# A change to a kernel

A Trainium2 kernel in raw Bass. Each change is traced through the code before it is run; then its result is given, and at the end why.

## The inputs

From the reference program:

~~~python
D_MODEL = 1024
BATCH = 1
SEQ = 256
DEPTH = 2
D_FF = 2816
CONV_K = 4
SSM_EXPAND = 2
SSM_INNER = SSM_EXPAND * D_MODEL
SSM_HEAD_DIM = 64
SSM_HEADS = SSM_INNER // SSM_HEAD_DIM
SSM_GROUPS = 4
SSM_STATE = 128
SSM_CONV_DIM = SSM_INNER + 2 * SSM_GROUPS * SSM_STATE
SSM_CHUNK = 128
DN_HEADS = 8
DN_HEAD_K = 128
DN_HEAD_V = 128
DN_K_DIM = DN_HEADS * DN_HEAD_K
DN_V_DIM = DN_HEADS * DN_HEAD_V
DN_CONV_DIM = 2 * DN_K_DIM + DN_V_DIM
DN_CHUNK = 64
IN_SPLIT_SIZES = (SSM_INNER, SSM_CONV_DIM, SSM_HEADS,
                  DN_CONV_DIM, DN_V_DIM, DN_HEADS, DN_HEADS,
                  D_MODEL, D_MODEL)
IN_DIM = sum(IN_SPLIT_SIZES)
EPS = 1e-6
CHUNK = 64
RET_HEADS = 4
RET_QK_DIM = 256
RET_V_DIM = 512
RET_QK_W = RET_HEADS * RET_QK_DIM
RET_V_W = RET_HEADS * RET_V_DIM
ROPE_THETA = 10000.0
CONV_CH = D_MODEL
CONV_WIDTH = 31
MEM_LEN = 256
X_HEADS = 4
X_HEAD_DIM = D_MODEL // X_HEADS
FFN_DIM = 2816
FFN_CONV_WIDTH = 3
IN_W = sum(IN_SPLITS)
RMS_EPS = 1e-6
def setup_inputs(seed=0):
    out = dict(first_inputs(seed))
    for name, value in second_inputs(seed + 1).items():
        if name != "x":
            out[name + "_2"] = value
    return out
def setup_inputs(seed=0):
    import zlib
    import numpy as np
    out = dict(_drawn_inputs(seed))
    spreads = {}
    factors = {'ssm_norm': 2.739,
     'dn_norm': 4.633,
     'ffn2_norm': 3.786,
     'b_gate_2': 8.0,
     'ret_gn_g_2': 6.023,
     'conv_ln_g_2': 5.057,
     'conv_ln_b_2': 5.543,
     'b_conv_out_2': 3.311,
     'norm_xattn_g_2': 8.0,
     'norm_mem_g_2': 8.0,
     'norm_ffn_g_2': 2.771,
     'ffn_dw_b_2': 4.072,
     'norm_final_g_2': 2.834}
    for name, (base, spread) in spreads.items():
        noise = np.random.default_rng([zlib.crc32(name.encode()), seed]).standard_normal(out[name].shape)
        drawn = base * np.exp(spread * noise) if base else spread * noise
        out[name] = __import__('jax').numpy.asarray(drawn.astype(out[name].dtype))
    for name, factor in factors.items():
        out[name] = (out[name] * factor).astype(out[name].dtype)
    return out
~~~

## The kernel

This version passes the check below. Parts that the changes do not touch are left out, as marked.

~~~python
from contextlib import ExitStack
from itertools import islice
import numpy as np
import concourse.bass as bass
from concourse import mybir
F32 = mybir.dt.float32
I32 = mybir.dt.int32
BF16 = mybir.dt.bfloat16
ACT = mybir.ActivationFunctionType
ALU = mybir.AluOpType
AX = mybir.AxisListType
P = 128
S = 256
NT = S // P
# ... lines 15 to 24 left out
EPS = 1e-6
LN_EPS = 1e-5
SSM_HEADS, SSM_P, SSM_GROUPS = 32, 64, 4
SSM_TILES = SSM_HEADS * SSM_P // P
DN_HEADS = 8
# ... lines 30 to 32 left out
BASE = 32
BLOCKS = P // BASE
HALF_P = P // 2
UNITS = DN_HEADS * NT
# ... lines 37 to 41 left out
LN_EXP, SILU_TANH, EXP_TANH = "natural_log_exp_and_others", "silu_and_others", "exp_and_others"
# ... lines 43 to 66 left out
        seen = {"act": 0, "dve": 0}
# ... lines 68 to 73 left out
    def filled(self, *key):
        return self.at[key] + 1
    def read(self, *key):
        return self.nth[key]
    def bank(self, *key):
        return self.banks[self.at[key] % len(self.banks)]
def many(L, name, n, reader, first=0):
    return [((L, name, i), reader) for i in range(first, first + n)]
# ... lines 82 to 86 left out
class Sems:
    def __init__(self, ctx, nc):
        self.nc, self.all = nc, []
        def sem(name):
            self.all.append(ctx.enter_context(nc.semaphore(name)))
            return self.all[-1]
# ... lines 93 to 108 left out
        self.chain_done = sem("chain_done")
        self.chain_read_act = sem("chain_read_act")
        self.chain_read_dve = sem("chain_read_dve")
# ... lines 112 to 118 left out
        self.act_step = sem("act_step")
        self.dve_step = sem("dve_step")
# ... lines 121 to 124 left out
        self.qkv_ready = sem("qkv_ready")
        self.z_tanh = sem("z_tanh")
        self.y_summed = sem("y_summed")
        self.small_by_dve = sem("small_by_dve")
# ... lines 129 to 131 left out
        self.scales_ready = sem("scales_ready")
        self.decay_ready = sem("decay_ready")
        self.mix_ready = sem("mix_ready")
        self.y_gated = sem("y_gated")
        self.squares_ready = sem("squares_ready")
# ... lines 137 to 142 stand in the diff
        self.o_gated = sem("o_gated")
        self.diag_ready = sem("diag_ready")
        self.diag_turned = sem("diag_turned")
# ... lines 146 to 149 left out
        self.beta_stored = sem("beta_stored")
        self.beta_loaded = sem("beta_loaded")
# ... lines 152 to 181 left out
        self.nc.gpsimd.sem_clear(range(first, first + n))
        self.nc.all_engine_barrier()
# ... lines 184 to 191 stand in the diff
def upto(L, name, n):
    return sum((PER1 if i < DEPTH else PER2).get(name, 0) for i in range(L)) + n
class Seen(dict):
    def up(self, name):
        self[name] = self.get(name, 0) + 1
        return self[name]
# ... lines 198 to 203 left out
        self.e, self.sems, self.banks, self.seen = e, sems, banks, Seen()
class Tensor:
    def __init__(self, e, sems, banks, ring, xT, ones, sums, raw):
        self.e, self.sems, self.banks, self.ring, self.xT, self.ones, self.sums = e, sems, banks, ring, xT, ones, sums
# ... lines 208 to 223 left out
    def open_chain(self, *key):
        j = CHAIN.at[key]
        assert j == self.next_chain, (key, CHAIN.order[self.next_chain])
        self.next_chain += 1
        n = len(CHAIN.banks)
        if j >= n:
            before, reader = CHAIN.order[j - n]
            if reader == "act":
                self.e.wait_ge(self.sems.chain_read_act, CHAIN.read(*before))
            else:
                self.e.wait_ge(self.sems.chain_read_dve, CHAIN.read(*before))
        return self.banks[CHAIN.bank(*key)]
# ... lines 236 to 251 left out
        ins = self.e.matmul(out, lhsT, rhs, start=start, stop=stop)
# ... lines 253 to 257 left out
        bank = self.open_bulk(*key)
# ... lines 259 to 274 left out
        bank = self.open_bulk(*key)
# ... lines 276 to 281 left out
        e, sems = self.e, self.sems
# ... lines 283 to 304 left out
        ins = product(X, 3, lambda g: s(3, g), "T3", False, last)
# ... lines 306 to 309 left out
        ins = product(Y, 0, lambda g: a(3, g), "T4", False, last)
# ... lines 311 to 313 left out
        e, sems = self.e, self.sems
# ... lines 315 to 330 left out
    def by_seven(self, L, name, n, sums, norm=None, by_token=False, opens=True):
        e, sems = self.e, self.sems
        where = by_sums(self.xT, sums.tx)
        made = {"T1": 1, "T2": 2, "T3": 3, "T4": 4}
        def ready(what, g):
            if what in ("B11", "B21"):
                e.wait_ge(sems.x_ready, scaled(norm) + g + 1 + (GROUPS if what == "B21" else 0))
            elif g == 0 and what in made:
                e.wait_ge(sems.tx_by_dve, TOKENS_FROM[L, name] + made[what])
        for i in range(n) if isinstance(n, int) else n:
            X, Y = self.open_bulk(L, name, (i, 0)), self.open_bulk(L, name, (i, 1))
            if opens and norm is not None and i < OPENING[norm]:
                self.opening((X[:, 0:S], Y[:, 0:S]), (True, True), norm, i > 0)
                if i == 0 and norm in (0, CLOSE1 + 1):
                    self.square_sums(norm)
                continue
            new = norm is not None and i == (OPENING[norm] if opens else 0)
            self.seven(sums, FAST_FROM[L, name] + i, range(GROUPS), X, Y, lambda what, g: where[what](g), True, True,
                       ready if new else None, new, by_token)
    def feed_out(self, L, name, feed_name, hid):
        e, sems, th = self.e, self.sems, self.sums.th
# ... lines 352 to 374 left out
        e, sems = self.e, self.sems
        bank = self.open_chain("ss", n)
# ... lines 377 to 385 left out
        e, sems = self.e, self.sems
# ... lines 387 to 421 left out
def bulk_jobs():
    spec = []
    for L in range(DEPTH):
        spec += both(L, "ffn1", KF) + both(L, "down1", PAIRS)
# ... lines 426 to 432 stand in the diff
        spec += both(L, "c_in", 8) + both(L, "q", 4) + both(L, "k", 4) + both(L, "v", 8)
        spec += both(L, "g", 8) + both(L, "gates", 8)
        spec += many(L, "kx", 4, "act") + [((L, "vx", (0, t)), "act") for t in range(NT)]
# ... lines 436 to 440 left out
def chain_jobs():
    ss = lambda n: [(("ss", n), "act")]
    spec = ss(0)
    for L in range(DEPTH):
        spec += ss(3 * L + 1)
        spec += [((L, "small", 0), "dve")]
# ... lines 447 to 453 stand in the diff
        for p in range(STEPS):
            if p < 16:
                spec += [((L, "y", p), "dve")]
            if p + 3 < 16:
# ... lines 458 to 465 stand in the diff
        spec += many(L, "o", 4, "act") + many(L, "o_norm", 4, "act")
# ... lines 467 to 471 left out
    for L in range(DEPTH, 2 * DEPTH):
        spec += many(L, "scores", 2, "dve")
        for hd in range(RET_HEADS):
# ... lines 475 to 483 left out
CHAIN = Jobs(chain_jobs(), (4, 5, 6, 7))
# ... lines 485 to 490 left out
def multiply_fast(L, name, at, chunks, parts, tokens, state=[0, 0], opening=0):
# ... lines 492 to 525 left out
    def __init__(self, arena, s, tx, c, th=None):
# ... lines 527 to 540 left out
class First:
    def __init__(self, arena, small):
        self.at = 0
        self.arena = arena
        take = self.take
        self.qkv = take(24 * S).rearrange("p (t n) -> p t n", n=S)
        self.xbc = take(24 * S).rearrange("p (t n) -> p t n", n=S)
        self.z_s = take(16 * S).rearrange("p (t n) -> p t n", n=S)
        self.z_d = take(8 * S).rearrange("p (t n) -> p t n", n=S)
        self.gate_s = take(8 * S).rearrange("p (t n) -> p t n", n=S)
        self.gate_d = take(8 * S).rearrange("p (t n) -> p t n", n=S)
# ... lines 552 to 562 left out
        self.seven_x = Seven(arena, sums_at, sums_at + 4096, sums_at + 6144)
# ... lines 564 to 574 left out
        self.dec = unit(take(16 * P))
# ... lines 576 to 579 left out
        self.sq = take(4 * S).rearrange("p (s n) -> p s n", s=2)
        self.sq_d = self.inv.rearrange("p h t n -> p (h t n)").rearrange("p (s n) -> p s n", s=4)
# ... lines 582 to 584 left out
        self.q_sq = self.z_s[:, 8:16, :].rearrange("p (i t) n -> p i t n", t=2)
# ... lines 586 to 604 left out
        def sm(n):
            nonlocal at
            at += n
            return small[:, at - n:at]
# ... lines 609 to 611 left out
        self.acs = sm(NT * NSM).rearrange("p (t n) -> p t n", n=NSM)
        self.aex = sm(NSM)
        self.suf = sm(8)
# ... lines 615 to 620 stand in the diff
        self.beta_t = sm(P)
        self.beta_b = sm(BASE)
        self.both_gains = sm(KD)
# ... lines 624 to 630 left out
    e, sems, seen, bk = a.e, a.sems, a.seen, a.banks
# ... lines 632 to 657 left out
    e.activation(m.rstd, m.rstd, ACT.Exp, scale=-0.5).then_inc(sems.rstd_ready, 1)
    e.wait_ge(sems.rstd_ready, seen.up("rstd_ready"))
def norm_by_dve(v, m, n, gain):
    e, sems = v.e, v.sems
# ... lines 662 to 665 left out
    e, sems = v.e, v.sems
# ... lines 667 to 686 left out
    e, sems, seen, bk = v.e, v.sems, v.seen, v.banks
# ... lines 688 to 694 left out
            e.wait_ge(sems.dve_step, seen["dve_step"])
# ... lines 696 to 706 left out
                    e.wait_ge(sems.dve_step, seen["dve_step"])
# ... lines 708 to 713 left out
def part_by_act(a, seven, L, name, i, before=None):
    e, sems = a.e, a.sems
# ... lines 716 to 721 left out
def opened_by_dve(v, m, L, name, low, high, i=0, rstd=None):
    e, sems, bk = v.e, v.sems, v.banks
# ... lines 724 to 727 left out
    e, sems, bk = v.e, v.sems, v.banks
# ... lines 729 to 732 left out
    e, sems, seen = a.e, a.sems, a.seen
# ... lines 734 to 744 left out
    e, sems, c = v.e, v.sems, FAST[f]
# ... lines 746 to 757 left out
    e, sems, c = g.e, g.sems, FAST[f]
# ... lines 759 to 773 left out
    e, sems = v.e, v.sems
# ... lines 775 to 781 left out
def join(v, seven, L, name, i, high=None, in_place=False, to=None):
    e, sems, seen, bk = v.e, v.sems, v.seen, v.banks
# ... lines 784 to 790 left out
    e.wait_ge(sems.dve_step, seen.up("dve_step"))
# ... lines 792 to 797 left out
        e.wait_ge(sems.dve_step, seen["dve_step"] + 1)
# ... lines 799 to 801 left out
    e.wait_ge(sems.dve_step, seen["dve_step"])
    e.tensor_tensor(quarter[:, 0, 1, :], quarter[:, 0, 1, :], Y[:, 2, :], ALU.add).then_inc(sems.bulk_read_dve, 1)
    seen.up("dve_step")
def ffn_by_dve(v, L, job, m, ring, opened=False):
    e, sems = v.e, v.sems
# ... lines 807 to 821 left out
def down_by_dve(v, m, L, name, n, scale, ring, ahead=0):
    e, sems, seen = v.e, v.sems, v.seen
# ... lines 824 to 838 left out
                            e.wait_ge(sems.dve_step, seen["dve_step"])
# ... lines 840 to 846 left out
    e, sems = g.e, g.sems
# ... lines 848 to 859 left out
def first_act(a, m, m2, L, par):
    e, sems, seen, bk = a.e, a.sems, a.seen, a.banks
# ... lines 862 to 874 left out
    e.wait_ge(sems.small_by_dve, upto(L, "small_by_dve", 1))
    e.activation(m.tmp[:, 1], m.tmp[:, 1], ACT.Exp).then_inc(sems.small_by_act, 1)
    seen.up("small_by_act")
    e.wait_ge(sems.small_by_dve, upto(L, "small_by_dve", 2))
    e.activation(m.tmp[:, 3], m.tmp[:, 2], ACT.Ln).then_inc(sems.small_by_act, 1)
    seen.up("small_by_act")
    e.wait_ge(sems.small_by_dve, upto(L, "small_by_dve", 3))
# ... lines 882 to 884 left out
    def conv_in(n):
        name, i = CONV1[n]
        dst = m.xbc if name == "xbc" else m.qkv
        if n < 2 or name == "xbc" and i in BY_SEVEN:
# ... lines 889 to 894 left out
            for kk in range(2):
                t = 2 * n + kk
                ins = e.activation(dst[:, t, :], m.pad[:, n % 2, kk, 3:3 + S], ACT.Identity, scale=col("xbc_w", 4 * t + 3),
                                   bias=col("xbc_b", t))
# ... lines 899 to 906 left out
        for kk in range(2):
            t = 2 * i + kk
            w = col("xbc_w" if name == "xbc" else "qkv_w", 4 * t + 3)
            bias = col("xbc_b", t) if name == "xbc" else 0.0
# ... lines 911 to 919 left out
            e.wait_ge(sems.qkv_ready, upto(L, "qkv_ready", i - 1))
# ... lines 921 to 923 left out
        e.wait_ge(sems.bulk_done, BULK.filled(L, "z_s", i))
        b = bk[BULK.bank(L, "z_s", i)]
        if i >= 2:
            e.wait_ge(sems.bulk_read_dve, BULK.read(L, "z_s", i - 2))
        e.activation(m.z_th[:, i % 2], b.rearrange("p (t n) -> p t n", n=S), ACT.Tanh, scale=0.5).then_inc(sems.z_tanh, 1)
        seen.up("z_tanh")
    def decay(p):
        e.wait_ge(sems.chain_read_dve, CHAIN.read(L, "seg", p))
        e.activation(m.seg[:, p % 3], m.seg[:, p % 3], ACT.Exp).then_inc(sems.decay_ready, 1)
# ... lines 933 to 938 left out
    e.preload_act_table_set(EXP_TANH)
    e.wait_ge(sems.chain_read_dve, CHAIN.read(L, "cum", 0))
    e.activation(m.suf, m.suf, ACT.Exp).then_inc(sems.act_step, 1)
# ... lines 942 to 955 stand in the diff
            z_tanh(i)
# ... lines 957 to 962 left out
        if p % 4 == 0 and p:
            g = p // 4 - 1
            e.wait_ge(sems.y_gated, upto(L, "y_gated", p))
# ... lines 966 to 969 left out
        if p % 4 == 2 and p > 4:
            g = p // 4 - 1
            e.wait_ge(sems.chain_done, CHAIN.filled(L, "y_norm", g))
            e.activation(m.rn_s[:, g, :], bk[CHAIN.bank(L, "y_norm", g)][:, 0:S], ACT.Copy).then_inc(sems.chain_read_act, 1)
    conv_tanh(11)
    e.preload_act_table_set(LN_EXP)
    e.wait_ge(sems.chain_read_act, CHAIN.read(L, "y_norm", SSM_GROUPS - 1))
    e.activation(m.rn_s, m.rn_s, ACT.Ln, scale=1.0 / 512, bias=EPS).then_inc(sems.act_step, 1)
    e.wait_ge(sems.act_step, seen.up("act_step"))
    e.activation(m.rn_s, m.rn_s, ACT.Exp, scale=-0.5).then_inc(sems.rnorm_ready, 1)
    seen.up("rnorm_ready")
    e.preload_act_table_set(EXP_TANH)
    def squares(dst, src):
        e.activation(dst.rearrange("p (t n) -> p t n", n=S), src, ACT.Square).then_inc(sems.squares_ready, 1)
# ... lines 984 to 994 stand in the diff
            if name == "z_d":
# ... lines 996 to 1005 left out
    def rnorm(name, i, dst, scale, guard):
        e.wait_ge(sems.chain_done, CHAIN.filled(L, name, i))
        b = bk[CHAIN.bank(L, name, i)]
        e.activation(dst, b[:, :], ACT.Ln, scale=scale, bias=guard).then_inc(sems.chain_read_act, 1)
# ... lines 1010 to 1024 stand in the diff
        e.activation(m.eg[:, 2 * i:2 * i + 2, :],
# ... lines 1026 to 1033 stand in the diff
    block = lambda x, b: units(x)[b * BASE:(b + 1) * BASE, :, b * BASE:(b + 1) * BASE]
    def gate(i):
# ... lines 1036 to 1047 stand in the diff
    for odd in range(2):
        e.dma_start(m.base_d.rearrange("q (c o i) -> q c o i", o=2, i=BASE)[:, :, odd, :],
                    m.base[3][odd * HALF_P:(odd + 1) * HALF_P]).then_inc(sems.base_stored, 16)
    e.wait_ge(sems.base_stored, 32 * (L + 1))
    e.wait_ge(sems.chain_done, CHAIN.filled(L, "kv_rows", 3))
    for b in range(BLOCKS):
        e.dma_start(m.diag_t[b * BASE:(b + 1) * BASE], by_unit(m.base_d)[:, b].rearrange("u i j -> i u j")).then_inc(sems.base_loaded, 16)
    for b in range(BLOCKS):
        e.dma_start(block(m.inv_t, b), by_unit(m.base_d)[:, b].rearrange("u i j -> i u j")).then_inc(sems.diag_loaded, 16)
    e.wait_ge(sems.bulk_done, BULK.filled(L, "gate_s", 3))
    e.activation(m.gate_s[:, 6:8, :], bk[BULK.bank(L, "gate_s", 3)].rearrange("p (t n) -> p t n", n=S), ACT.Tanh, scale=0.5).then_inc(sems.bulk_read_act, 1)
    def negated(name, i, dst, rows, n):
        e.wait_ge(sems.chain_done, CHAIN.filled(L, name, i))
        b = bk[CHAIN.bank(L, name, i)]
        e.activation(dst, b[rows, :].rearrange("p (u n) -> p u n", n=n), ACT.Copy, scale=-1.0).then_inc(sems.chain_read_act, 1)
    e.wait_ge(sems.diag_ready, upto(L, "diag_ready", 1))
# ... lines 1064 to 1070 left out
    for name, dst in (("u0", lambda i: m.v_new[:, 4 * i:4 * i + 4, 0, :]), ("wt", lambda i: m.wt[:, 4 * i:4 * i + 4, :]),
                      ("state", lambda i: m.state[:, 4 * i:4 * i + 4, :]), ("v1", lambda i: m.v_new[:, 4 * i:4 * i + 4, 1, :])):
        for i in range(2):
            e.wait_ge(sems.chain_done, CHAIN.filled(L, name, i))
            b = bk[CHAIN.bank(L, name, i)]
            e.activation(dst(i), b.rearrange("p (h n) -> p h n", n=P), ACT.Copy).then_inc(sems.chain_read_act, 1)
    for i in range(4):
        e.wait_ge(sems.chain_done, CHAIN.filled(L, "o", i))
        b = bk[CHAIN.bank(L, "o", i)]
        e.activation(m.qkv[:, 2 * i:2 * i + 2, :], b.rearrange("p (t n) -> p t n", n=S), ACT.Copy).then_inc(sems.chain_read_act, 1)
# ... lines 1081 to 1087 stand in the diff
    e.preload_act_table_set(SILU_TANH)
    if L == DEPTH - 1:
        e.wait_ge(sems.mem_loaded, 16)
        for j in range(KD):
            e.activation(m2.memx[:, j, :], m2.mem[:, j, :], ACT.Square).then_inc(sems.mem_squared, 1)
    ffn_by_act(a, L, "ffn2", m)
    if L == DEPTH - 1:
# ... lines 1095 to 1097 left out
        e.activation(m2.rstd_m, bk[CHAIN.bank("ss_mem", 0)][:, 0:S], ACT.Ln, scale=1.0 / D, bias=EPS).then_inc(sems.chain_read_act, 1)
        e.wait_ge(sems.chain_read_act, CHAIN.read("ss_mem", 0))
        e.activation(m2.rstd_m, m2.rstd_m, ACT.Exp, scale=-0.5).then_inc(sems.mem_rstd, 1)
    seen.check(L)
def first_dve(v, m, m2, L, par, par_next, cst, ring, ones):
    e, sems, seen, bk = v.e, v.sems, v.seen, v.banks
# ... lines 1104 to 1106 left out
    tt, ts, stt = e.tensor_tensor, e.tensor_scalar, e.scalar_tensor_tensor
# ... lines 1108 to 1128 left out
    e.wait_ge(sems.chain_done, CHAIN.filled(L, "small", 0))
# ... lines 1130 to 1133 left out
    e.wait_ge(sems.chain_read_dve, CHAIN.read(L, "small", 0))
# ... lines 1135 to 1138 left out
    e.wait_ge(sems.small_by_dve, seen.up("small_by_dve"))
# ... lines 1140 to 1142 left out
    e.wait_ge(sems.dve_step, seen.up("dve_step"))
    tt(t(6), t(1), t(6), ALU.subtract).then_inc(sems.dve_step, 1)
    e.wait_ge(sems.dve_step, seen.up("dve_step"))
    tt(t(6), t(6), t(5), ALU.mult).then_inc(sems.dve_step, 1)
    e.wait_ge(sems.dve_step, seen.up("dve_step"))
    stt(t(7), t(0), 0.0, t(6), ALU.max, ALU.add).then_inc(sems.dve_step, 1)
    e.wait_ge(sems.dve_step, seen.up("dve_step"))
    e.wait_ge(sems.small_by_act, upto(L, "small_by_act", 3))
    tt(m.sp, t(7), t(3), ALU.add).then_inc(sems.dve_step, 1)
    e.wait_ge(sems.dve_step, seen.up("dve_step"))
# ... lines 1153 to 1174 left out
                    e.wait_ge(sems.dve_step, seen["dve_step"] - 1)
# ... lines 1176 to 1190 left out
        e.wait_ge(sems.chain_done, CHAIN.filled(L, "cum", 0))
# ... lines 1192 to 1195 left out
        e.wait_ge(sems.dve_step, seen["dve_step"])
# ... lines 1197 to 1200 left out
        e.wait_ge(sems.dve_step, seen["dve_step"])
        e.tensor_copy(parts[0], m.eight).then_inc(sems.dve_step, 1)
        e.wait_ge(sems.dve_step, seen.up("dve_step"))
# ... lines 1204 to 1206 left out
        e.wait_ge(sems.dve_step, seen["dve_step"])
        e.tensor_copy(m.eight, parts[2]).then_inc(sems.dve_step, 1)
        e.wait_ge(sems.dve_step, seen.up("dve_step"))
        e.tensor_copy(parts[1], m.eight).then_inc(sems.dve_step, 1)
        e.wait_ge(sems.dve_step, seen.up("dve_step"))
# ... lines 1212 to 1216 left out
    for n in range(12):
# ... lines 1218 to 1221 left out
        conv(n)
        if ROWS_AT <= n < ROWS_AT + 8 and n not in BY_SEVEN:
# ... lines 1224 to 1232 stand in the diff
            e.tensor_copy(m.acT[0:3 * SPREAD, :], b[0:3 * SPREAD, 0:S]).then_inc(sems.chain_read_dve, 1)
    e.wait_ge(sems.small_by_act, upto(L, "small_by_act", 5))
    e.tensor_copy(m.ksc[:, :, 0], m.suf).then_inc(sems.dve_step, 1)
    seen.up("dve_step")
    stt(m.ksc[:, :, 1], m.eg1, -1.0, m.beta[:, :, 1], ALU.mult, ALU.mult).then_inc(sems.dve_step, 1)
# ... lines 1238 to 1259 left out
        for hh in range(2):
# ... lines 1261 to 1266 left out
        e.wait_ge(sems.decay_ready, upto(L, "decay_ready", p + 1))
# ... lines 1268 to 1302 left out
            e.wait_ge(sems.squares_ready, upto(L, "squares_ready", g + 1))
            tt(m.sq_s[:, 0:2, :], m.sq_s[:, 0:2, :], m.sq_s[:, 2:4, :], ALU.add).then_inc(sems.dve_step, 1)
            e.wait_ge(sems.dve_step, seen.up("dve_step"))
# ... lines 1306 to 1315 left out
        e.wait_ge(sems.rnorm_ready, upto(L, "rnorm_ready", 1))
# ... lines 1317 to 1338 left out
    e.wait_ge(sems.normed, seen["normed"])
    e.memset(m.inv_t, 0.0)
    def branch_s(i):
        e.wait_ge(sems.bulk_done, BULK.filled(L, "branch_s", i))
        b = bk[BULK.bank(L, "branch_s", i)]
# ... lines 1344 to 1357 stand in the diff
        dst, sc = (m.k_sc, m.ksc) if i < 4 else (m.v_beta, m.beta)
# ... lines 1359 to 1364 stand in the diff
        e.wait_ge(sems.eg_ready, upto(L, "eg_ready", i + 1))
        for hh in range(2):
# ... lines 1367 to 1370 left out
        ins.then_inc(sems.chain_read_dve, 1)
        eg = m.eg[:, 2 * i:2 * i + 2, :]
        tt(eg, eg, m.qkv[:, 2 * i:2 * i + 2, P:S], ALU.mult).then_inc(sems.scales_ready, 1)
# ... lines 1374 to 1376 left out
    for i in range(4):
        e.wait_ge(sems.decay_ready, upto(L, "decay_ready", 16 + i + 1))
        e.wait_ge(sems.chain_done, CHAIN.filled(L, "kk", i))
        tt(two(m.nT, i), four(bk[CHAIN.bank(L, "kk", i)]), two(m.dec, i), ALU.mult).then_inc(sems.chain_read_dve, 1)
    for i in range(4):
# ... lines 1382 to 1389 stand in the diff
    e.wait_ge(sems.beta_loaded, 32 * (L + 1))
    e.wait_ge(sems.blocks_loaded, 32 * (L + 1))
    tt(turned, turned, m.beta_b.unsqueeze(1).to_broadcast([P, BASE, BASE]), ALU.mult).then_inc(sems.dve_step, 1)
    e.wait_ge(sems.dve_step, seen.up("dve_step"))
# ... lines 1394 to 1403 left out
    for i in range(4, 8):
        kv_rows(i)
    for i in range(4):
# ... lines 1407 to 1438 stand in the diff
        stt(x, x, 0.5, m.z_d[:, 2 * i:2 * i + 2, :], ALU.mult, ALU.mult).then_inc(sems.o_gated, 1)
# ... lines 1440 to 1445 stand in the diff
        if i:
# ... lines 1447 to 1452 left out
            stt(mt, m.gate_d[:, 2 * i:2 * i + 2, :], 1.0, mt, ALU.add, ALU.mult).then_inc(sems.dve_step, 1)
# ... lines 1454 to 1483 left out
def first_pool(g, m, L, cst, ring):
    e, sems, seen = g.e, g.sems, g.seen
    feed_by_pool(g, m, L, "ffn1")
    for i in range(len(BY_SEVEN)):
        weights_by_pool(g, m.seven_xbc, ring, FAST_FROM[L, "xbc_7"] + i)
    e.wait_ge(sems.chain_done, CHAIN.filled(L, "kv_rows", 3))
    e.memset(m.inv64[0:BASE, :, BASE:2 * BASE], 0.0)
    e.wait_ge(sems.diag_turned, upto(L, "diag_turned", 1))
    e.tensor_copy(m.inv64[0:BASE, :, 0:BASE], m.diag[0:BASE])
    e.tensor_copy(m.inv64[BASE:2 * BASE, :, BASE:2 * BASE], m.diag[BASE:2 * BASE]).then_inc(sems.diag_ready, 1)
    seen.up("diag_ready")
    feed_by_pool(g, m, L, "ffn2")
    seen.check(L)
def first_pe(t, m, m2, L, par, cst):
    e, sems = t.e, t.sems
    const = lambda name, n=P: cst[:, K0[name]:K0[name] + n]
    ident = const("ident")
# ... lines 1501 to 1526 left out
    for i in range(1, 12):
# ... lines 1528 to 1533 left out
        if i == CUM_AT:
# ... lines 1535 to 1537 left out
            e.matmul(bank[:, 0:NSM], const("upto"), la[:, 0, :], start=True, stop=True)
            e.matmul(bank[:, NSM:NSM + SSM_HEADS], const("upto"), la[:, 1, 0:SSM_HEADS], start=True, stop=False)
# ... lines 1540 to 1548 stand in the diff
            for tt_ in range(NT):
                ins = e.transpose(bank[0:3 * SPREAD, tt_ * P:(tt_ + 1) * P], m.split[:, tt_].rearrange("p i n -> p (i n)"), ident)
# ... lines 1551 to 1568 left out
    for p in range(STEPS):
# ... lines 1570 to 1581 left out
        if p % 4 == 2 and p > 4:
            g = p // 4 - 1
            bank = t.open_chain(L, "y_norm", g)
# ... lines 1585 to 1592 stand in the diff
        t.part((L, "branch_s", i), m.xbc, 2 * KD, half)
# ... lines 1594 to 1615 stand in the diff
    for name, first in (("kk", 8), ("kq", 0)):
        for i in range(4):
            bank = t.open_chain(L, name, i)
            for hh in range(2):
                x, k = m.qkv[:, first + 2 * i + hh, :], m.qkv[:, 8 + 2 * i + hh, :]
                for tt_ in range(NT):
                    u = hh * NT + tt_
                    ins = e.matmul(bank[:, u * P:(u + 1) * P], k[:, tt_ * P:(tt_ + 1) * P], x[:, tt_ * P:(tt_ + 1) * P],
                                   start=True, stop=True)
# ... lines 1625 to 1632 stand in the diff
    beside()
    for i in range(4, 8):
        kv_rows(i)
# ... lines 1636 to 1639 left out
    e.wait_ge(sems.diag_turned, upto(L, "diag_turned", 1))
# ... lines 1641 to 1700 left out
    e.wait_ge(sems.chain_read_act, CHAIN.read(L, "v1", 1))
    e.wait_ge(sems.scales_ready, upto(L, "scales_ready", 4))
    e.wait_ge(sems.masked_ready, upto(L, "masked_ready", 4))
    for i in range(4):
        bank = t.open_chain(L, "o", i)
        for hh in range(2):
            hd = 2 * i + hh
            e.matmul(bank[:, hh * S:hh * S + P], m.v_new[:, hd, 0, :], m.aqk[:, hd, 0, :], start=True, stop=True)
            e.matmul(bank[:, hh * S + P:(hh + 1) * S], m.state[:, hd, :], m.eg[:, hd, :], start=True, stop=False)
            ins = e.matmul(bank[:, hh * S + P:(hh + 1) * S], m.v_new[:, hd, 1, :], m.aqk[:, hd, 1, :],
# ... lines 1711 to 1719 stand in the diff
    t.plain_and_seven(L, "branch_d", m.qkv, m.seven_d, lambda k: e.wait_ge(sems.o_gated, upto(L, "o_gated", k // 2 + 1)))
    t.plain_and_seven(L, "w_out", m.merged, m.seven, lambda k: e.wait_ge(sems.merge_ready, upto(L, "merge_ready", k // 2 + 1)))
# ... lines 1722 to 1780 left out
def second_act(a, m, L, par):
# ... lines 1782 to 1797 left out
    for i in range(8):
# ... lines 1799 to 1801 left out
        for t in range(NT):
            n = NT * i + t
            ins = e.activation(m.v[:, t, i * S:(i + 1) * S].rearrange("p (f n) -> p f n", n=P), src[:, :, t, :], ACT.Copy,
                               accum_out=m.vsum[:, n:n + 1])
# ... lines 1806 to 1833 left out
    def rnorm(name, i, slot, n):
        e.wait_ge(sems.chain_done, CHAIN.filled(L, name, i))
        b = bk[CHAIN.bank(L, name, i)]
        e.activation(m.rn[:, slot, :], b[:, 0:S], ACT.Ln, scale=1.0 / n, bias=LN_EPS).then_inc(sems.chain_read_act, 1)
        e.wait_ge(sems.chain_read_act, CHAIN.read(L, name, i))
        e.activation(m.rn[:, slot, :], m.rn[:, slot, :], ACT.Exp, scale=-0.5).then_inc(sems.rnorm_ready, 1)
        seen.up("rnorm_ready")
# ... lines 1841 to 1863 left out
    for hd in range(X_HEADS):
        b = bk[CHAIN.bank(L, "xs", hd)]
        e.wait_ge(sems.max_ready, upto(L, "max_ready", hd + 1))
        for t in range(NT):
            n = NT * hd + t
            ins = e.activation(m.p[:, hd, t, :], b[:, t * S:(t + 1) * S], ACT.Exp, scale=1.0 / 16,
                               bias=m.mx[:, n:n + 1], accum_out=m.sums[:, n:n + 1])
# ... lines 1871 to 2162 left out
def second_pe(t, m, L, cst):
    e, sems = t.e, t.sems
    ident, ones = cst[:, K0["ident"]:K0["ident"] + P], cst[:, K0["ones"]:K0["ones"] + P]
# ... lines 2166 to 2302 left out
def program(nc, hT_d, memT_d, pos_d, p1, w1, p2, w2, cst_d, dmask_d, outT):
    with ExitStack() as ctx:
        sb = lambda name, n, dt=F32: ctx.enter_context(nc.sbuf_tensor(name, [P, n], dt))
        arena = sb("arena", ARENA)
        hT = sb("hT", KD * S)[:, :].rearrange("p (k n) -> p k n", n=S)
        xT = sb("xT", KD * S)[:, :].rearrange("p (k n) -> p k n", n=S)
        ring = sb("ring", RING * SLOT)[:, :].rearrange("p (r n) -> p r n", n=SLOT)
# ... lines 2310 to 2316 stand in the diff
        scratch = lambda name, n: nc.dram_tensor(name, (UNITS * BLOCKS, n), F32, kind="Internal").ap()
        m1 = First(arena, small)
# ... lines 2319 to 2394 left out
def by_columns(w):
    n = w.shape[1]
    return w.reshape(KD, P, n // 256, 2, P).transpose(2, 1, 3, 0, 4).reshape(-1, P, SLOT)
# ... lines 2398 to 2431 left out
def pack_first(a, l):
    cuts = np.cumsum([0, 2048, 3072, 32, 3072, 1024, 8, 8, 1024, 1024])
    w = a["w_in"][l]
# ... lines 2435 to 2441 stand in the diff
    parts = [per_feature(a["ffn1_norm"][l]), per_feature(a["mix_norm"][l]), per_feature(a["ffn2_norm"][l]),
# ... lines 2443 to 2491 left out
~~~

## The check

Each version is built for the chip and then run in the instruction-level simulator with its race detector on. The run must end, and the outputs must be finite and agree with the reference within bounds. A version can fail by a data race, a semaphore race, a deadlock, NaN or inf, wrong values, a read of memory that it has not written, or a refusal by the build. The simulator fills memory that was never written with NaN and refuses most reads of bytes that still belong to an earlier tile.

## Change 1, to the kernel above

~~~diff
--- before.py
+++ after.py
@@ -137,6 +137,7 @@
         self.rnorm_ready = sem("rnorm_ready")
         self.normed = sem("normed")
         self.o_squared = sem("o_squared")
+        self.beta_scaled = sem("beta_scaled")
         self.eg_ready = sem("eg_ready")
         self.masked_ready = sem("masked_ready")
         self.merge_ready = sem("merge_ready")
@@ -184,8 +185,8 @@
 BY_SEVEN = (2, 5, 6, 9, 10)
 PER1 = {"opened": 2 + len(BY_SEVEN), "silu_ready": 2 * KF, "conv_done": 24, "features_ready": 12, "qkv_tanh": 12, "qkv_ready": 12, "z_tanh": 8, "gates_ready": 7, "base_solved": 1, "zd_gated": 4,
         "y_summed": 4, "small_by_dve": 4, "small_by_act": 5, "dt_ready": 1, "split_ready": 1,
-        "scales_ready": 4, "decay_ready": 20, "mix_ready": 16, "y_gated": 16, "squares_ready": 16, "rnorm_ready": 9, "o_squared": 4,
-        "normed": 12, "eg_ready": 4, "masked_ready": 4, "merge_ready": 4, "o_gated": 4, "diag_ready": 1, "diag_turned": 1}
+        "scales_ready": 4, "decay_ready": 20, "mix_ready": 16, "y_gated": 16, "squares_ready": 12, "rnorm_ready": 6, "o_squared": 4, "beta_scaled": 1,
+        "normed": 8, "eg_ready": 4, "masked_ready": 4, "merge_ready": 4, "o_gated": 4, "diag_ready": 1, "diag_turned": 1}
 PER2 = {"silu_ready": KF, "conv_done": 1, "features_ready": 8, "small_by_dve": 1, "squares_ready": 5, "rnorm_ready": 5,
         "normed": 4, "merge_ready": 4, "tanh_ready": 8, "gates_ready": 8, "v_ready": 8, "rotated": 8, "c_normed": 8, "max_ready": 4, "probs_ready": 8,
         "gate_ready": KF, "taps_done": KF, "mem_ready": 8, "v_centred": 8, "squares_summed": 6}
@@ -426,7 +427,7 @@
         for i in range(12):
             spec += [((L, "xbc_7", (BY_SEVEN.index(i), b)), "dve") for b in range(2)] if i in BY_SEVEN else many(L, "xbc", 1, "act" if i > 1 else "dve", i)
         spec += many(L, "z_s", 8, "dve") + many(L, "qkv", 12, "act") + both(L, "z_d", 4) + both(L, "gate_s", 3)
-        spec += many(L, "branch_s", 2, "dve") + many(L, "gate_d", 4, "act") + many(L, "gate_s", 1, "act", 3) + many(L, "branch_s", 6, "dve", 2)
+        spec += many(L, "branch_s", 1, "dve") + many(L, "gate_d", 4, "act") + many(L, "gate_s", 1, "act", 3) + many(L, "branch_s", 7, "dve", 1)
         spec += both(L, "branch_d", PAIRS) + both(L, "w_out", PAIRS)
         spec += both(L, "ffn2", KF) + both(L, "down2", PAIRS)
     for L in range(DEPTH, 2 * DEPTH):
@@ -447,7 +448,7 @@
         for i in range(ROWS_AT, ROWS_AT + 8):
             spec += [((L, "x_rows", i - ROWS_AT), "dve")]
             if i == CUM_AT:
-                spec += [((L, "cum", 0), "dve"), ((L, "beta", 0), "dve")]
+                spec += [((L, "cum", 0), "dve")]
             if i == CUM_T_AT:
                 spec += [((L, "cum_t", 0), "dve")]
         spec += many(L, "cb", SSM_GROUPS, "dve") + many(L, "seg", 3, "dve")
@@ -458,8 +459,9 @@
                 spec += [((L, "seg", p + 3), "dve")]
             if p % 4 == 2 and p > 4:
                 spec += [((L, "y_norm", p // 4 - 1), "act")]
-        spec += many(L, "k_norm", 4, "act") + many(L, "g_seg", 4, "dve") + many(L, "kk", 4, "dve") + many(L, "kq", 4, "dve")
-        spec += many(L, "kv_rows", 8, "dve")
+        spec += many(L, "kv_rows", 4, "dve") + [((L, "beta", 0), "dve")]
+        spec += many(L, "g_seg", 4, "dve") + many(L, "kk", 4, "dve") + many(L, "kq", 4, "dve")
+        spec += many(L, "kv_rows", 4, "dve", 4)
         spec += many(L, "at32", 2, "dve") + [((L, "x32", 0), "act")] + many(L, "tat32", 2, "act")
         spec += many(L, "at64", 2, "dve") + many(L, "tat64", 2, "act")
         spec += many(L, "u0", 2, "act") + many(L, "wt", 2, "act") + many(L, "state", 2, "act") + many(L, "v1", 2, "act")
@@ -615,6 +617,8 @@
         self.eg1 = sm(8)
         self.beta = sm(16).rearrange("p (h t) -> p h t", t=NT)
         self.ksc = sm(16).rearrange("p (h t) -> p h t", t=NT)
+        self.beta_r = sm(16).rearrange("p (h t) -> p h t", t=NT)
+        self.k_ss, self.k_ln, self.k_r = sm(16), sm(16), sm(16).rearrange("p (h t) -> p h t", t=NT)
         self.acT = sm(S // 2).bitcast(BF16)
         self.eight = sm(NT * SPREAD // 2).bitcast(BF16).rearrange("p (t n) -> p t n", n=SPREAD)
         self.pick = sm(SPREAD // 2).bitcast(BF16)
@@ -942,14 +946,9 @@
     seen.up("act_step")
     e.activation(m.eg1, m.acs[:, 1, ACOL:NSM], ACT.Exp).then_inc(sems.small_by_act, 1)
     seen.up("small_by_act")
-    e.wait_ge(sems.chain_read_dve, CHAIN.read(L, "beta", 0))
-    e.dma_start(m.beta_d.rearrange("(u b) i -> u (b i)", b=BLOCKS), m.beta_t[0:UNITS, :]).then_inc(sems.beta_stored, 16)
     z_tanh(0)
     for p in range(3):
         decay(p)
-    e.wait_ge(sems.beta_stored, 16 * (L + 1))
-    for odd in range(2):
-        e.dma_start(m.beta_b[odd * HALF_P:(odd + 1) * HALF_P, :], m.beta_d).then_inc(sems.beta_loaded, 16)
     for p in range(STEPS):
         name, i = BESIDE[p]
         if name == "z_s":
@@ -984,11 +983,16 @@
         seen.up("squares_ready")
     seven = m.seven_x
     for name, dst, before in (("z_d", m.z_d, None), ("gate_s", m.gate_s, "z_d")):
-        if name == "gate_s":
-            e.wait_ge(sems.qkv_ready, upto(L, "qkv_ready", 12))
-            squares(m.sq[:, 0, :], m.qkv[:, 8:10, :])
-            squares(m.sq[:, 1, :], m.qkv[:, 10:12, :])
         for i in range(4 if name == "z_d" else 3):
+            if name == "gate_s" and i == 1:
+                for b in range(4):
+                    e.wait_ge(sems.chain_done, CHAIN.filled(L, "kv_rows", b))
+                    for j in range(4):
+                        u = 4 * b + j
+                        ins = e.activation(m.z_s[:, 8 + 2 * b + j // 2, (j % 2) * P:(j % 2 + 1) * P], bk[CHAIN.bank(L, "kv_rows", b)][:, j * P:(j + 1) * P],
+                                           ACT.Square, accum_out=m.k_ss[:, u:u + 1])
+                ins.then_inc(sems.act_step, 1)
+                seen.up("act_step")
             part_by_act(a, seven, L, name, i, before and (before, (2 + i, 1)))
             e.wait_ge(sems.bulk_read_dve, BULK.read(L, name, (i, 1)))
             low, high = seven.c[:, i % 2, 0, :], dst[:, 2 * i + 1, :]
@@ -1010,15 +1014,16 @@
         e.wait_ge(sems.chain_read_act, CHAIN.read(L, name, i))
         e.activation(dst, dst, ACT.Exp, scale=-0.5).then_inc(sems.rnorm_ready, 1)
         seen.up("rnorm_ready")
-    for i in range(4):
-        if 1 <= i < 3:
-            e.wait_ge(sems.normed, upto(L, "normed", SSM_GROUPS + i))
-            squares(m.sq[:, (i + 1) % 2, :], m.qkv[:, 2 * i + 10:2 * i + 12, :])
-        rnorm("k_norm", i, m.sq[:, i % 2, :], 1.0, EPS)
-    for i in range(4):
-        e.activation(m.q_sq[:, i], m.qkv[:, 2 * i:2 * i + 2, :], ACT.Square, scale=P * EPS ** 0.5).then_inc(sems.squares_ready, 1)
-        seen.up("squares_ready")
-    e.preload_act_table_set(EXP_TANH)
+    e.wait_ge(sems.act_step, seen["act_step"])
+    e.activation(m.k_ln, m.k_ss, ACT.Ln, bias=EPS).then_inc(sems.act_step, 1)
+    e.wait_ge(sems.act_step, seen.up("act_step"))
+    e.activation(m.k_r.rearrange("p h t -> p (h t)"), m.k_ln, ACT.Exp, scale=-0.5).then_inc(sems.rnorm_ready, 1)
+    seen.up("rnorm_ready")
+    e.activation(m.k_ss, m.k_ln, ACT.Copy, scale=-0.5).then_inc(sems.act_step, 1)
+    seen.up("act_step")
+    e.wait_ge(sems.chain_read_dve, CHAIN.read(L, "beta", 0))
+    e.dma_start(m.beta_d.rearrange("(u b) i -> u (b i)", b=BLOCKS), m.beta_t[0:UNITS, :]).then_inc(sems.beta_stored, 16)
+    e.wait_ge(sems.act_step, seen["act_step"])
     for i in range(4):
         e.wait_ge(sems.chain_done, CHAIN.filled(L, "g_seg", i))
         b = bk[CHAIN.bank(L, "g_seg", i)]
@@ -1026,8 +1031,11 @@
                      b.rearrange("p (h t n) -> p h t n", t=NT, n=P)[:, :, 1, :], ACT.Exp).then_inc(sems.eg_ready, 1)
         seen.up("eg_ready")
         e.wait_ge(sems.chain_read_dve, CHAIN.read(L, "g_seg", i))
-        d = m.dec[:, 2 * i:2 * i + 2]
-        e.activation(d, d, ACT.Exp).then_inc(sems.decay_ready, 1)
+        for hd in range(2 * i, 2 * i + 2):
+            for t in range(NT):
+                d, u = m.dec[:, hd, t, :], NT * hd + t
+                ins = e.activation(d, d, ACT.Exp, bias=m.k_ss[:, u:u + 1])
+        ins.then_inc(sems.decay_ready, 1)
         seen.up("decay_ready")
     units = lambda x: x.rearrange("p h t n -> p (h t) n")
     by_unit = lambda x: x.rearrange("(u b) (i j) -> u b i j", b=BLOCKS, j=BASE)
@@ -1036,12 +1044,19 @@
         e.wait_ge(sems.bulk_done, BULK.filled(L, "gate_d", i))
         b = bk[BULK.bank(L, "gate_d", i)]
         e.activation(m.gate_d[:, 2 * i:2 * i + 2, :], b.rearrange("p (t n) -> p t n", n=S), ACT.Tanh, scale=0.5).then_inc(sems.bulk_read_act, 1)
+    e.wait_ge(sems.beta_stored, 16 * (L + 1))
+    for odd in range(2):
+        e.dma_start(m.beta_b[odd * HALF_P:(odd + 1) * HALF_P, :], m.beta_d).then_inc(sems.beta_loaded, 16)
     e.wait_ge(sems.chain_read_dve, CHAIN.read(L, "kk", 3))
     for b in range(BLOCKS):
         e.dma_start(by_unit(m.blocks_d)[:, b].rearrange("u i j -> i u j"), block(m.nT, b)).then_inc(sems.blocks_stored, 16)
     e.wait_ge(sems.blocks_stored, 16 * BLOCKS * (L + 1))
     for odd in range(2):
         e.dma_start(m.base[0][odd * HALF_P:(odd + 1) * HALF_P].rearrange("p i j -> p (i j)"), m.blocks_d).then_inc(sems.blocks_loaded, 16)
+    for i in range(4):
+        e.activation(m.q_sq[:, i], m.qkv[:, 2 * i:2 * i + 2, :], ACT.Square, scale=P * EPS ** 0.5).then_inc(sems.squares_ready, 1)
+        seen.up("squares_ready")
+    e.preload_act_table_set(EXP_TANH)
     for i in range(4):
         gate(i)
     e.wait_ge(sems.base_solved, upto(L, "base_solved", 1))
@@ -1081,7 +1096,11 @@
         e.wait_ge(sems.chain_read_act, CHAIN.read(L, "o", i))
         squares(m.sq_d[:, i, :], m.qkv[:, 2 * i:2 * i + 2, :])
     for i in range(4):
-        rnorm("o_norm", i, m.sq_d[:, i, :], 1.0 / P, P * EPS * EPS)
+        e.wait_ge(sems.chain_done, CHAIN.filled(L, "o_norm", i))
+        e.activation(m.sq_d[:, i, :], bk[CHAIN.bank(L, "o_norm", i)][:, :], ACT.Ln, scale=1.0 / P, bias=P * EPS * EPS).then_inc(sems.chain_read_act, 1)
+        e.wait_ge(sems.chain_read_act, CHAIN.read(L, "o_norm", i))
+        e.activation(m.sq_d[:, i, :], m.sq_d[:, i, :], ACT.Exp, scale=-0.5).then_inc(sems.rnorm_ready, 1)
+        seen.up("rnorm_ready")
     for i in range(1, PAIRS):
         part_by_act(a, m.seven_d, L, "branch_d", i)
     norm_by_act(a, m, 3 * L + 2, row("ffn2_norm", KD))
@@ -1224,9 +1243,6 @@
             rows(n - ROWS_AT)
         if n == CUM_AT:
             running_sums()
-            e.wait_ge(sems.chain_done, CHAIN.filled(L, "beta", 0))
-            b = bk[CHAIN.bank(L, "beta", 0)]
-            e.tensor_copy(m.beta_t[0:UNITS, :], b[0:UNITS, 0:P]).then_inc(sems.chain_read_dve, 1)
         if n == CUM_T_AT:
             e.wait_ge(sems.chain_done, CHAIN.filled(L, "cum_t", 0))
             b = bk[CHAIN.bank(L, "cum_t", 0)]
@@ -1344,14 +1360,6 @@
         if i == 6:
             e.wait_ge(sems.bulk_read_act, BULK.read(L, "gate_s", 3))
         stt(m.merged[:, i, :], m.gate_s[:, i, :], 1.0, b[:, 0:S], ALU.add, ALU.mult).then_inc(sems.bulk_read_dve, 1)
-    for i in range(4):
-        if i == 2:
-            branch_s(0)
-        e.wait_ge(sems.rnorm_ready, upto(L, "rnorm_ready", 1 + i + 1))
-        x = m.qkv[:, 8 + 2 * i:10 + 2 * i, :]
-        tt(x, x, m.sq[:, i % 2, :].rearrange("p (t n) -> p t n", n=S), ALU.mult).then_inc(sems.normed, 1)
-        seen.up("normed")
-    branch_s(1)
     def kv_rows(i):
         e.wait_ge(sems.chain_done, CHAIN.filled(L, "kv_rows", i))
         b = bk[CHAIN.bank(L, "kv_rows", i)]
@@ -1359,6 +1367,16 @@
         hs = slice(2 * (i % 4), 2 * (i % 4) + 2)
         tt(dst[:, hs].rearrange("p h t n -> p (h t) n"), b.rearrange("p (u n) -> p u n", n=P),
            sc[:, hs, :].rearrange("p h t -> p (h t)").unsqueeze(2).to_broadcast([P, 4, P]), ALU.mult).then_inc(sems.chain_read_dve, 1)
+    e.wait_ge(sems.rnorm_ready, upto(L, "rnorm_ready", 2))
+    tt(m.beta_r, m.beta, m.k_r, ALU.mult).then_inc(sems.beta_scaled, 1)
+    seen.up("beta_scaled")
+    tt(m.ksc, m.ksc, m.k_r, ALU.mult).then_inc(sems.dve_step, 1)
+    e.wait_ge(sems.dve_step, seen.up("dve_step"))
+    for i in range(4):
+        kv_rows(i)
+    e.wait_ge(sems.chain_done, CHAIN.filled(L, "beta", 0))
+    e.tensor_copy(m.beta_t[0:UNITS, :], bk[CHAIN.bank(L, "beta", 0)][0:UNITS, 0:P]).then_inc(sems.chain_read_dve, 1)
+    branch_s(0)
     for i in range(4):
         e.wait_ge(sems.chain_done, CHAIN.filled(L, "g_seg", i))
         b = bk[CHAIN.bank(L, "g_seg", i)]
@@ -1382,8 +1400,6 @@
         e.wait_ge(sems.chain_done, CHAIN.filled(L, "kq", i))
         x = two(m.aqk, i)
         tt(x, four(bk[CHAIN.bank(L, "kq", i)]), two(m.dec, i), ALU.mult).then_inc(sems.chain_read_dve, 1)
-    for i in range(4):
-        kv_rows(i)
     turned, x, part, x_t = m.base
     e.tensor_copy(x, const("eye", BASE * BASE // 2).rearrange("p (i c) -> p i c", i=BASE)).then_inc(sems.dve_step, 1)
     seen.up("dve_step")
@@ -1407,32 +1423,32 @@
         x = two(m.aqk, i)
         tt(x, x, const("upto").unsqueeze(1).to_broadcast([P, 4, P]), ALU.mult).then_inc(sems.masked_ready, 1)
         seen.up("masked_ready")
-    branch_s(2)
+    branch_s(1)
     e.wait_ge(sems.base_loaded, 16 * BLOCKS * (L + 1))
     e.transpose(m.diag.rearrange("p u n -> p (u n)"), m.diag_t.rearrange("p u n -> p (u n)")).then_inc(sems.diag_turned, 1)
     seen.up("diag_turned")
-    beta = m.beta.rearrange("p h t -> p (h t)")
+    beta = m.beta_r.rearrange("p h t -> p (h t)")
     for i in range(2):
         rows_ = slice((2 * i + 1) * BASE, (2 * i + 2) * BASE)
         e.wait_ge(sems.chain_done, CHAIN.filled(L, "at32", i))
         tt(m.ax32[rows_], bk[CHAIN.bank(L, "at32", i)][rows_, :].rearrange("p (u n) -> p u n", n=BASE),
            beta[rows_].unsqueeze(2).to_broadcast([BASE, UNITS, BASE]), ALU.mult).then_inc(sems.chain_read_dve, 1)
-    branch_s(3)
+    branch_s(2)
     for i in range(2):
         some = slice(8 * i, 8 * i + 8)
         e.wait_ge(sems.chain_done, CHAIN.filled(L, "at64", i))
         tt(m.ax64[HALF_P:P, some], bk[CHAIN.bank(L, "at64", i)][HALF_P:P, :].rearrange("p (u n) -> p u n", n=HALF_P),
            beta[HALF_P:P, some].unsqueeze(2).to_broadcast([HALF_P, 8, HALF_P]), ALU.mult).then_inc(sems.chain_read_dve, 1)
+    branch_s(3)
     branch_s(4)
+    for i in range(4):
+        x = m.sq_d[:, i, :].rearrange("p (t n) -> p t n", n=S)
+        e.wait_ge(sems.squares_ready, upto(L, "squares_ready", SSM_GROUPS + 4 + i + 1))
+        tt(x, x, m.q_sq[:, i], ALU.add).then_inc(sems.o_squared, 1)
+        seen.up("o_squared")
     branch_s(5)
     for i in range(4):
-        x = m.sq_d[:, i, :].rearrange("p (t n) -> p t n", n=S)
-        e.wait_ge(sems.squares_ready, upto(L, "squares_ready", SSM_GROUPS + 8 + i + 1))
-        tt(x, x, m.q_sq[:, i], ALU.add).then_inc(sems.o_squared, 1)
-        seen.up("o_squared")
-    branch_s(6)
-    for i in range(4):
-        e.wait_ge(sems.rnorm_ready, upto(L, "rnorm_ready", 1 + 4 + i + 1))
+        e.wait_ge(sems.rnorm_ready, upto(L, "rnorm_ready", 1 + 1 + i + 1))
         x = m.qkv[:, 2 * i:2 * i + 2, :]
         stt(x, x, col("dn_norm"), m.sq_d[:, i, :].rearrange("p (t n) -> p t n", n=S), ALU.mult, ALU.mult).then_inc(sems.normed, 1)
         e.wait_ge(sems.normed, seen.up("normed"))
@@ -1440,6 +1456,7 @@
         seen.up("o_gated")
     e.wait_ge(sems.o_gated, seen["o_gated"])
     sums_by_dve(v, m.qkv, m.seven_d, TOKENS_FROM[L, "branch_d"])
+    branch_s(6)
     branch_s(7)
     weights_by_dve(v, m.seven_d, ring, FAST_FROM[L, "branch_d"] + 1)
     for i in range(PAIRS):
@@ -1540,9 +1557,6 @@
             e.matmul(bank[:, NSM:NSM + SSM_HEADS], const("ones"), la[:, 0, 0:SSM_HEADS], start=False, stop=True)
             e.matmul(bank[:, NSM + SSM_HEADS:2 * NSM], const("upto"), la[:, 1, SSM_HEADS:NSM], start=True, stop=True)
             e.matmul(bank[:, 2 * NSM:2 * NSM + 8], const("after"), la[:, 0, ACOL:NSM], start=True, stop=True).then_inc(sems.chain_done, 1)
-            bank = t.open_chain(L, "beta", 0)
-            e.wait_ge(sems.small_by_dve, upto(L, "small_by_dve", 4))
-            e.transpose(bank[0:UNITS, 0:P], m.beta.rearrange("p h t -> p (h t)"), ident).then_inc(sems.chain_done, 1)
         if i == CUM_T_AT:
             bank = t.open_chain(L, "cum_t", 0)
             e.wait_ge(sems.split_ready, upto(L, "split_ready", 1))
@@ -1585,8 +1599,19 @@
             e.wait_ge(sems.y_summed, upto(L, "y_summed", g + 1))
             e.matmul(bank[:, 0:S], const("ones"), m.sq_s[:, 0, :], start=True, stop=True).then_inc(sems.chain_done, 1)
     e.wait_ge(sems.tx_by_dve, TOKENS_FROM[L, "z_d"] + 4)
-    for name, n in (("z_d", 4), ("gate_s", 3)):
-        t.by_seven(L, name, n, m.seven_x)
+    t.by_seven(L, "z_d", 4, m.seven_x)
+    t.by_seven(L, "gate_s", (0,), m.seven_x)
+    def kv_rows(i):
+        bank = t.open_chain(L, "kv_rows", i)
+        for hh in range(2):
+            for tt_ in range(NT):
+                ins = e.transpose(bank[:, (hh * NT + tt_) * P:(hh * NT + tt_ + 1) * P],
+                                  m.qkv[:, 8 + 2 * i + hh, tt_ * P:(tt_ + 1) * P], ident)
+        ins.then_inc(sems.chain_done, 1)
+    e.wait_ge(sems.qkv_ready, upto(L, "qkv_ready", 12))
+    for i in range(4):
+        kv_rows(i)
+    t.by_seven(L, "gate_s", (1, 2), m.seven_x)
     halves = iter(range(16))
     def beside():
         i, half = divmod(next(halves), 2)
@@ -1594,22 +1619,12 @@
     def norm_sums(name, i, squares):
         bank = t.open_chain(L, name, i)
         e.matmul(bank[:, :], const("ones"), squares, start=True, stop=True).then_inc(sems.chain_done, 1)
-    for i in range(4):
-        if i == 1:
-            e.wait_ge(sems.normed, upto(L, "normed", SSM_GROUPS))
-        if i:
-            beside()
-        e.wait_ge(sems.squares_ready, upto(L, "squares_ready", SSM_GROUPS + i + 1))
-        norm_sums("k_norm", i, m.sq[:, i % 2, :])
+    e.wait_ge(sems.normed, upto(L, "normed", SSM_GROUPS))
     beside()
-    e.wait_ge(sems.normed, upto(L, "normed", SSM_GROUPS + 4))
-    def kv_rows(i):
-        bank = t.open_chain(L, "kv_rows", i)
-        for hh in range(2):
-            for tt_ in range(NT):
-                ins = e.transpose(bank[:, (hh * NT + tt_) * P:(hh * NT + tt_ + 1) * P],
-                                  m.qkv[:, 8 + 2 * i + hh, tt_ * P:(tt_ + 1) * P], ident)
-        ins.then_inc(sems.chain_done, 1)
+    beside()
+    bank = t.open_chain(L, "beta", 0)
+    e.wait_ge(sems.beta_scaled, upto(L, "beta_scaled", 1))
+    e.transpose(bank[0:UNITS, 0:P], m.beta_r.rearrange("p h t -> p (h t)"), ident).then_inc(sems.chain_done, 1)
     for i in range(4):
         spread("g_seg", i, SSM_HEADS)
     t.product((L, "gate_d", 0), xT)
@@ -1625,8 +1640,6 @@
             ins.then_inc(sems.chain_done, 1)
     flat = lambda x: x.rearrange("p h t n -> p (h t) n")
     inv_t, nT = flat(m.inv_t), flat(m.nT)
-    for i in range(4):
-        kv_rows(i)
     for i in range(1, 4):
         t.product((L, "gate_d", i), xT)
     t.product((L, "gate_s", 3), xT)
@@ -1711,9 +1724,11 @@
                            start=False, stop=True)
         ins.then_inc(sems.chain_done, 1)
     beside()
+    beside()
     for i in range(4):
         e.wait_ge(sems.o_squared, upto(L, "o_squared", i + 1))
         norm_sums("o_norm", i, m.sq_d[:, i, :])
+    beside()
     beside()
     beside()
     assert next(halves, None) is None
@@ -2310,7 +2325,7 @@
         cst = sb("cst", NK)
         pars = [sb(f"par{i}", NP) for i in range(2)]
         rstd = sb("rstd", S)[:, :]
-        small = sb("small", 848)
+        small = sb("small", 912)
         ones = sb("ones", P)[:, :]
         banks = [ctx.enter_context(nc.psum_tensor(f"bank{i}", [P, BANK], F32)) for i in range(8)]
         sems = Sems(ctx, nc)
@@ -2435,7 +2450,7 @@
     z_s, xbc, dt, qkv, z_d, b, al, g_s, g_d = (w[:, cuts[i]:cuts[i + 1]] for i in range(9))
     branch_s, gate_s = by_features(a["ssm_w_branch"][l]), by_columns(g_s)
     chunks = [by_pairs(a["ffn1_w_in"][l]), by_sevens(a["ffn1_w_out"][l]), by_columns(xbc), by_columns(z_s),
-              by_columns(qkv), by_columns(z_d), gate_s[:3], branch_s[:2], by_columns(g_d), gate_s[3:], branch_s[2:],
+              by_columns(qkv), by_columns(z_d), gate_s[:3], branch_s[:1], by_columns(g_d), gate_s[3:], branch_s[1:],
               by_columns(a["dn_w_branch"][l]), by_features(a["w_out"][l]), by_pairs(a["ffn2_w_in"][l]),
               by_sevens(a["ffn2_w_out"][l])]
     zero = np.zeros(DN_HEADS, np.float32)
~~~

### Trace

1. Hunks in order.
- Semaphore `beta_scaled` is added. Per-layer counts change: `squares_ready` 12, `rnorm_ready` 6, `normed` 8.
- Bulk jobs: one `branch_s` before `gate_d`, seven after `gate_s` 3. `pack_first` cuts its weights the same way.
- Chain jobs: `beta` leaves `cum`. `k_norm` goes. `kv_rows` 0..3 and then `beta` now precede `g_seg`, `kk`, `kq`; `kv_rows` 4..7 follow.
- `First`: `beta_r`, `k_ss`, `k_ln`, `k_r`, 16 columns each. `small` grows from 848 to 912.
- ACT: early beta DMAs are removed; squares of `kv_rows` banks with `accum_out`; Ln, Exp, Copy on [P,16]; beta DMAs later; per-tile `bias` in the decay Exp; `q_sq` moved; `o_norm` inlined.
- DVE: early beta copy and k scaling are removed; `beta_r` and `ksc` scaled; `kv_rows` 0..3 moved earlier and the beta copy moved later, behind them; `branch_s` calls shifted; `beta_r` used for at32/at64.
- PE: early beta transpose is removed; `gate_s` split as (0,) and (1, 2); `kv_rows` 0..3 between them; beta transpose later; `beside` calls moved.

2. Is the space right? The four new pieces take 4 × 16 = 64, and 848 + 64 = 912. It closes exactly.

3. Do the counts agree? ACT `rnorm_ready`: 1 (SSM) + 1 (`k_r`) + 4 (`o_norm`) = 6. DVE waits for 2, then 1+1+i+1 = 3..6, which fits. `squares_ready`: 4 SSM + 4 `q_sq` + 4 of o = 12; DVE waits for 4+4+i+1 = 9..12, the o squares, which follow `q_sq` on ACT. `normed`: 4 + 4 = 8. `beside`: PE loses 3 + 1 and keeps one where it then adds one, plus one before `o_norm` and one after it. Removed calls are three in `if i: beside()`, while the single later call stays and a second joins it, so +1 +1 +1 = 3. Total 16 is kept, consistent with the assert.

4. Is the algebra kept? `kk` and `kq` use `lhsT` k, so key j lies on partitions. `dec` becomes exp(seg − 0.5·ln(ss_j + EPS)), which carries r_j for both products. The row factor r_i of `kk` comes with `beta_r`, through `beta_b`, at32 and at64. `ksc` times `k_r` gives `k_sc` its r, and `v_beta` keeps plain `beta`. u = 2(2b+hh)+t matches `NT * hd + t`. The values agree.

5. New ACT operands. Four activations per bank read [P,128] of PSUM and write `z_s[:, 8..15]`, with `accum_out` one column of `k_ss`. The trip b=0, j=0 writes tile 8 left half, column 0; b=3, j=3 writes tile 15 right half, column 15. Those tiles are the `q_sq` place. Earlier gating reads of z are behind `y_gated`, which ACT waits on for the group squares. Ln waits for `act_step`, the Exp reads `k_ln` after a wait, and the Copy overwrites `k_ss` after that Ln is done. The decay Exp waits `act_step` again before using the bias. Closed by `e.wait_ge(sems.act_step, seen["act_step"])`.

6. Bank collisions: ACT and DVE both read `kv_rows` banks, and the Trainium skill on PSUM says two engines' reads in one bank and quadrant collide. DVE's first `kv_rows` stands behind `rnorm_ready` 2, raised by an ACT instruction that depends on all sixteen squares. PE reuses such a bank only after the DVE reader in `CHAIN.order`, which comes later still. No overlap.

7. Is there a cycle? PE does z_d, gate_s 0, then waits `qkv_ready` 12 and fills `kv_rows` 0..3. ACT does z_d and gate_s 0, waits for those banks, then gate_s 1. DVE reaches `rnorm_ready` 2 after its gate joins. PE does gate_s 1, 2 and two halves of `branch_s` 0, then `beta` needs `kv_rows` 0 read by DVE, which needs only ACT. ACT then waits the `beta` copy before g_seg. In `by_seven`, the tuple goes through `else n`, and `norm` None skips `OPENING`. No loop found.

8. Moved event: which unchanged waits name `kv_rows` 3? Two: ACT before the `diag_t` loads, and Pool:
`e.wait_ge(sems.chain_done, CHAIN.filled(L, "kv_rows", 3))`
`e.memset(m.inv64[0:BASE, :, BASE:2 * BASE], 0.0)`.
In the passing code PE issued `kk` 0..3 and `kq` 0..3 before `kv_rows` 0..3, so this count also meant that the last PE read of the k tiles `m.qkv[:, 8:16]` was over. Matmuls complete in program order per the Trainium skill on TensorE, so that held.

9. In the new order `kv_rows` 3 completes before gate_s 1 and 2, before `beta`, before `g_seg`, and before `kk`/`kq`, which still read `k = m.qkv[:, 8 + 2 * i + hh, :]`. Pool has only `ffn1` feeding and `xbc_7` weights ahead of the wait, all long finished. So the memset of `inv64` fires right after the four transposes.

10. Does `inv64` share bytes with anything still live then? Its definition is in the left-out lines. The printed shapes speak: `inv64` is 16 units × 64 = 1024 columns, `diag` and `diag_t` 16 × 32 = 512 each, in all 2048, and the k tiles are 8 × 256 = 2048. Exactly these buffers are first written behind `kv_rows` 3, by Pool and by ACT; `diag` is written by DVE behind the ACT load. That count was the last read of k, since `kv_rows` 4..7 read only v. A guard of that form serves a place that k occupies. The exact placement stays unprinted.

11. Following that placement: Pool zeroes 512 columns on partitions 0..31 of k while PE has all of `kk` and `kq` ahead, with no semaphore from those products to Pool before the memset. The later Pool copies wait `diag_turned`, which comes behind DVE's `kk` and `kq` work, so they are ordered. ACT's `diag_t` loads come behind `base_solved`, and DVE consumes `kq` before solving, so those hold too. Only the memset is exposed. If `inv64` lay instead over the `seven_x` scratch, gate_s 1 and 2 would be read beside the memset, again unordered; only a place dead before that moment would be safe.

12. Weighing: the counts, the algebra, the bank order and the new ACT chain close. What remains is the Pool wait left on an event that moved ahead of `kk` and `kq`. The forecast is a race between Pool's memset of `inv64` and PE's reads of k; wrong values would follow but the detector would be met first. The doubt is the unprinted arena placement.

Verdict before the run: it fails with a data race (chance of passing: 17 in 100).

### Result

The version failed with a data race.

~~~text
RaceCondition: Single-core race (core 0)
READ(arena) without proper synchronization with prior op WRITE(arena) which is Pool instruction #70, but this READ is only synchronized with Pool instructions through #69.
Prior Instruction I-14098 :  PL Memset wait:S[chain_done]>=57 out=[dt.float32@arena_set+3104:[[36864, 32], [64, 16], [1, 32]]] mode=Const constant=0 
Current Instruction I-16888 :  PE Matmult wait:S[chain_read_dve]>=55 out=[dt.float32@bank4_set:[[512, 128], [1, 128]]] in=[dt.float32@arena_set+3072:[[36864, 128], [1, 128]], dt.float32@arena_set+3072:[[36864, 128], [1, 128]]] start_tensor_calc=True stop_tensor_calc=True tile_size=(128, 128) tile_position=(0, 0) 
~~~

## Trying a fix

Steps 8 to 11 found it: Pool's "chain_done" >= 57 is kv_rows 3, and the write at 3104, inside inv64, precedes PE's kk read at 3072. Both waits on that count should name kq 3, the new last reader of k.

~~~diff
--- before.py
+++ after.py
@@ -1065,5 +1065,5 @@
                     m.base[3][odd * HALF_P:(odd + 1) * HALF_P]).then_inc(sems.base_stored, 16)
     e.wait_ge(sems.base_stored, 32 * (L + 1))
-    e.wait_ge(sems.chain_done, CHAIN.filled(L, "kv_rows", 3))
+    e.wait_ge(sems.chain_done, CHAIN.filled(L, "kq", 3))
     for b in range(BLOCKS):
         e.dma_start(m.diag_t[b * BASE:(b + 1) * BASE], by_unit(m.base_d)[:, b].rearrange("u i j -> i u j")).then_inc(sems.base_loaded, 16)
@@ -1504,5 +1504,5 @@
     for i in range(len(BY_SEVEN)):
         weights_by_pool(g, m.seven_xbc, ring, FAST_FROM[L, "xbc_7"] + i)
-    e.wait_ge(sems.chain_done, CHAIN.filled(L, "kv_rows", 3))
+    e.wait_ge(sems.chain_done, CHAIN.filled(L, "kq", 3))
     e.memset(m.inv64[0:BASE, :, BASE:2 * BASE], 0.0)
     e.wait_ge(sems.diag_turned, upto(L, "diag_turned", 1))
~~~

Once kq 3 is counted, PE has finished the kv_rows 0..3, kk and kq reads of k, so both writes are ordered. No count or space changes, and those products need nothing from the delayed memset, so no cycle appears. The main risk is a fault hidden so far: DVE now writes k_sc before kk and kq, and its place in the arena is unprinted. Chance of passing: 77 in 100.

The patched version passed the check.

The run confirms that the race reported is gone and shows no other; the patched version was not run on a chip. The Pool hunk cures the fault, since the memset now waits for the last PE read of k. It gives up the overlap of that memset with `gate_s` 1 and 2 and the products. The ACT hunk was not tested alone and may add nothing, as step 11 holds those loads to be ordered already.

## Why change 1 failed

A wait on a count raised by PE's matmuls or transposes also covers the matmuls and transposes that PE issued before the one counted. Matmuls complete in program order, as step 8 says. Before the change PE filled `kv_rows` 0..3 after `kk` and `kq`, so the unchanged Pool wait protected k.

The Trainium skill's overview calls unsynchronised access to the same memory a real hazard, so on a chip zeros could land in k before those products read it (not run).

The trace in hindsight. The forecast before the first run was right. Step 8 decided it, and step 9 followed the new order. The result settles the doubt in step 10, which inferred the place of `inv64` from sizes because its definition is left out. `m.qkv` is the first `take` of `First`, so tile t starts at 256t, and `inv64` lies on tiles 12 to 15; step 11's alternative over the `seven_x` scratch falls. The exposed reads are those of `kk` and `kq` 2 and 3.

Step 3 says "PE loses 3 + 1"; three `beside` calls are removed and three added, as its own later sentences count. Step 11's claim that ACT's loads are ordered rests partly on left-out lines, since the increment of `base_solved` is not printed. The passing run had both waits on `kq` 3, so it does not test that claim. The risk named for `k_sc` did not show in the patched version.

To carry over. When a producer is moved earlier on its engine, list every unchanged wait on its semaphore count and check which earlier reads and writes that count was also standing for, above all where the waiter overwrites a reused buffer.
